# A change to a kernel

A Trainium2 kernel in Tile. Each change is traced through the code before it is run; then its result is given, and at the end why.

## The inputs

From the reference program:

~~~python
D_MODEL = 1024
BATCH = 1
SEQ = 2048
DEPTH = 1
N_META = 16
D_MIX = D_MODEL
D_POOL = D_MIX // 4
POOL_WINDOWS = (2, 4, 8, 16)
POOL_GROUPS = len(POOL_WINDOWS)
POOL_GW = D_POOL // POOL_GROUPS
D_CONV = D_MIX // 4
CONV_K = 31
D_RNN = D_MIX - D_POOL - D_CONV
RG_HEADS = 8
RG_HD = D_RNN // RG_HEADS
RG_CONV_K = 4
RG_C = 8.0
D_IN = D_POOL + 2 * D_CONV + 2 * D_RNN
D_FF = 4 * D_MODEL
EPS = 1e-6
kernel_name = "hymba_pool_conformer_rglru_hybrid"
_drawn_inputs = setup_inputs
def setup_inputs(seed: int = 0) -> dict:
    key = jax.random.key(seed)
    ks = jax.random.split(key, 24)
    f32 = jnp.float32
    L = DEPTH
    def nrm(k, shape, scale):
        return jax.random.normal(k, shape, f32) * scale
    u = jax.random.uniform(ks[15], (L, D_RNN), f32, 0.9, 0.999)
    a0 = u ** (1.0 / RG_C)
    rg_lambda = jnp.log(a0) - jnp.log1p(-a0)
    return {
        "x": nrm(ks[0], (BATCH, SEQ, D_MODEL), 1.0),
        "meta_tokens": nrm(ks[1], (N_META, D_MODEL), 1.0),
        "mix_norm_g": 1.0 + nrm(ks[2], (L, D_MODEL), 0.05),
        "w_in": nrm(ks[3], (L, D_MODEL, D_IN), D_MODEL ** -0.5),
        "pool_w": nrm(ks[4], (L, POOL_GROUPS, POOL_GW, POOL_GW), POOL_GW ** -0.5),
        "pool_scale": 1.0 + nrm(ks[5], (L, D_POOL), 0.1),
        "convb_dw_w": nrm(ks[6], (L, CONV_K, D_CONV), CONV_K ** -0.5),
        "convb_dw_b": nrm(ks[7], (L, D_CONV), 0.02),
        "convb_ln_g": 1.0 + nrm(ks[8], (L, D_CONV), 0.05),
        "convb_ln_b": nrm(ks[9], (L, D_CONV), 0.02),
        "convb_pw_w": nrm(ks[10], (L, D_CONV, D_CONV), D_CONV ** -0.5),
        "rg_conv_w": nrm(ks[11], (L, RG_CONV_K, D_RNN), RG_CONV_K ** -0.5),
        "rg_conv_b": nrm(ks[12], (L, D_RNN), 0.02),
        "rg_w_a": nrm(ks[13], (L, RG_HEADS, RG_HD, RG_HD), RG_HD ** -0.5),
        "rg_b_a": nrm(ks[14], (L, D_RNN), 0.02),
        "rg_w_x": nrm(ks[16], (L, RG_HEADS, RG_HD, RG_HD), RG_HD ** -0.5),
        "rg_b_x": nrm(ks[17], (L, D_RNN), 0.02),
        "rg_lambda": rg_lambda,
        "w_out": nrm(ks[18], (L, D_MIX, D_MODEL), D_MIX ** -0.5),
        "mlp_norm_g": 1.0 + nrm(ks[19], (L, D_MODEL), 0.05),
        "w_up": nrm(ks[20], (L, D_MODEL, D_FF), D_MODEL ** -0.5),
        "w_down": nrm(ks[21], (L, D_FF, D_MODEL), D_FF ** -0.5),
        "final_norm_g": 1.0 + nrm(ks[22], (D_MODEL,), 0.05),
    }
def setup_inputs(seed=0):
    import zlib
    import numpy as np
    out = dict(_drawn_inputs(seed))
    spreads = {}
    factors = {'convb_dw_b': 5.024,
     'convb_ln_g': 3.646,
     'convb_ln_b': 8.0,
     'rg_b_a': 64.0,
     'rg_b_x': 47.266}
    for name, (base, spread) in spreads.items():
        noise = np.random.default_rng([zlib.crc32(name.encode()), seed]).standard_normal(out[name].shape)
        drawn = base * np.exp(spread * noise) if base else spread * noise
        out[name] = __import__('jax').numpy.asarray(drawn.astype(out[name].dtype))
    for name, factor in factors.items():
        out[name] = (out[name] * factor).astype(out[name].dtype)
    return out
~~~

## The kernel

This version passes the check below. Parts that the changes do not touch are left out, as marked.

~~~python
import numpy as np
import concourse.bass as bass
import concourse.bacc as bacc
import concourse.tile as tile
from concourse import mybir
from concourse.bass_utils import run_bass_kernel_spmd
F32 = mybir.dt.float32
F32R = mybir.dt.float32r
AF = mybir.ActivationFunctionType
ALU = mybir.AluOpType
P = 128
D = 1024
KB = D // P
NT = 512
NCH = 4
META = 16
W0 = NT + META
FG = 4
EPS = 1e-6
# ... lines 20 to 30 stand in the diff
    ("rcb", 4), ("cb", 2), ("lng", 2), ("lnb", 2), ("rcw", 16), ("cw", 62),
]
_VOFF = {}
_o = 0
for _n, _c in _VECS:
    _VOFF[_n] = (_o, _c)
    _o += _c
NVEC = _o
_WORDER = (
    [("bv", 0, 2), ("bg", 0, 4), ("bv", 1, 3), ("bg", 1, 5)]
    + [("cx", i, 10 + i) for i in range(4)]
# ... lines 42 to 48 stand in the diff
    from contextlib import ExitStack
    es = ExitStack()
# ... lines 51 to 56 stand in the diff
        return f"{s}_{uid[0]}"
    def t_(tag, cols, bufs, dt=F32):
        shape = [P] + (list(cols) if isinstance(cols, (list, tuple)) else [cols])
        return sb.tile(shape, dt, name=nm(tag), tag=tag, bufs=bufs)
    def ps_main():
        return pm.tile([P, NT], F32, name=nm("pm"), tag="pm")
    def ps_back():
        return pb.tile([P, NT], F32, name=nm("pb"), tag="pb")
    def split(hi, lo, src):
        A.activation(out=hi, in_=src, func=AF.Copy)
        V.tensor_tensor(out=lo, in0=src, in1=hi.bitcast(F32), op=ALU.subtract)
    vec = t_("vec", NVEC, 1)
    nc.sync.dma_start(out=vec, in_=vecs)
    def vc(name, i=0):
        o, _ = _VOFF[name]
        return vec[:, o + i : o + i + 1]
    def vr(name):
        o, n = _VOFF[name]
        return vec[:, o : o + n]
    ones = t_("ones", P, 1, F32R)
    V.memset(ones.bitcast(F32), 1.0)
    eps = t_("eps", 1, 1)
    V.memset(eps, EPS)
    invw = []
# ... lines 81 to 94 stand in the diff
        V.tensor_scalar(out=al, in0=lam, scalar1=-1.0, scalar2=None, op0=ALU.mult)
        V.tensor_scalar(out=m, in0=al, scalar1=0.0, scalar2=None, op0=ALU.max)
        V.tensor_tensor(out=al, in0=al, in1=lam, op=ALU.max)
        A.activation(out=e, in_=al, func=AF.Exp, scale=-1.0)
        V.tensor_scalar(out=den, in0=e, scalar1=2.0, scalar2=None, op0=ALU.add)
        V.reciprocal(den, den)
        V.tensor_tensor(out=w, in0=e, in1=den, op=ALU.mult)
        V.tensor_tensor(out=w2, in0=w, in1=w, op=ALU.mult)
        NTERM = 10
        V.tensor_scalar(out=q, in0=w2, scalar1=1.0 / (2 * NTERM + 1), scalar2=1.0 / (2 * NTERM - 1), op0=ALU.mult, op1=ALU.add)
        for i in range(NTERM - 2, -1, -1):
            V.tensor_tensor(out=q, in0=q, in1=w2, op=ALU.mult)
            V.tensor_scalar(out=q, in0=q, scalar1=1.0 / (2 * i + 1), scalar2=None, op0=ALU.add)
        V.tensor_tensor(out=q, in0=q, in1=w, op=ALU.mult)
        V.scalar_tensor_tensor(out=q, in0=q, scalar=2.0, in1=m, op0=ALU.mult, op1=ALU.add)
        csp = t_("csp", (2, 4), 1)
        V.tensor_scalar(out=csp[:, 0, :], in0=q, scalar1=-8.0, scalar2=None, op0=ALU.mult)
        V.tensor_scalar(out=csp[:, 1, :], in0=q, scalar1=4.0, scalar2=None, op0=ALU.mult)
        cst["csp"] = csp
        yield 2500
    tail_b = [t_(f"tlb{i}", 30, 1) for i in range(2)]
    tail_a = [t_(f"tla{i}", 16, 1) for i in range(2)]
    tail_x = [t_(f"tlx{i}", 3, 1) for i in range(4)]
    state = [t_(f"st{i}", 1, 1) for i in range(4)]
    class Weights:
        def __init__(self, srcs):
            self.srcs = srcs
            self.raw = {}
            self.hl = {}
            self.nd = 0
# ... lines 125 to 155 stand in the diff
            T.matmul(ps, wh, rh, start=(first and q == 0), stop=False)
            T.matmul(ps, wh, rl, start=False, stop=False)
            T.matmul(ps, wl, rh, start=False, stop=(last and q == n - 1))
    def split_new(src):
        n = src.shape[-1]
        hl = t_("hl", (2, W0), HLB, F32R)
        hi, lo = hl[:, 0, :n], hl[:, 1, :n]
        split(hi, lo, src)
        return hi, lo
    def colsum(src):
        n = src.shape[-1]
        hi, lo = split_new(src)
        ps = ps_back()
        T.matmul(ps[:, :n], ones, hi, start=True, stop=False)
        T.matmul(ps[:, :n], ones, lo, start=False, stop=True)
        return ps
    def rsqrt_of(pss, bounds, scale):
        rs = t_("rs", W0, 2)
        for ps, (c0, c1) in zip(pss, bounds):
            A.activation(out=rs[:, c0:c1], in_=ps[:, : c1 - c0], func=AF.Sqrt, bias=eps, scale=scale)
        c0, c1 = bounds[0][0], bounds[-1][1]
        V.reciprocal(rs[:, c0:c1], rs[:, c0:c1])
        return rs
    def add_square(ss, src, c0, c1, first):
# ... lines 180 to 186 stand in the diff
        pass
    ch = []
    for c in range(NCH):
        o = Chunk()
        o.c = c
        o.tw = W0 if c == 0 else NT
        o.off = META if c == 0 else 0
        o.ub, o.cx, o.z, o.ua = {}, {}, {}, {}
        o.y = {}
        o.done = set()
        o.held, o.tiles = [], {}
        ch.append(o)
    def subs_of(o, full=True):
        if o.c == 0:
            return [(0, 264), (264, 528)] if full else [(META, W0)]
        return [(0, NT)]
# ... lines 203 to 230 stand in the diff
        o.rs1 = rsqrt_of(pss, subs_of(o), 1.0 / D)
        yield 0
    def gen_x(o):
        o.x = []
# ... lines 235 to 247 stand in the diff
            o.rs1 = rsqrt_of([colsum(ss[:, :NT])], subs_of(o), 1.0 / D)
            yield 3500
# ... lines 250 to 258 stand in the diff
        for kind, i, t in o.held:
            evac_w(o, kind, i, [t])
# ... lines 261 to 267 stand in the diff
        c, tw = o.c, o.tw
        subs = subs_of(o, kind != "z")
        def scaled(dst, d0):
            base = subs[0][0]
            for ps, (s0, s1) in zip(pss, subs):
                V.tensor_tensor(out=dst[:, d0 + s0 - base : d0 + s1 - base], in0=ps[:, : s1 - s0], in1=o.rs1[:, s0:s1], op=ALU.mult)
# ... lines 274 to 280 stand in the diff
            return
        def get():
            return o.tiles[kind, i] if late else ptile(o, kind, i)
        if kind == "bv":
            o.ub[i] = t = get()
            scaled(t, 30 - o.off)
        elif kind == "bg":
            t = o.ub[i]
            b0 = 30 - o.off
            g = o.tiles[kind, i] if late else t_("s", W0, SBF)
            scaled(g, 0)
            A.activation(out=g[:, :tw], in_=g[:, :tw], func=AF.Sigmoid)
            V.tensor_tensor(out=t[:, b0 : b0 + tw], in0=t[:, b0 : b0 + tw], in1=g[:, :tw], op=ALU.mult)
            if c == 0:
                V.memset(t[:, 0:b0], 0.0)
            else:
                V.tensor_copy(t[:, 0:30], tail_b[i])
            if c < NCH - 1:
                V.tensor_copy(tail_b[i], t[:, 512:542])
            o.done.add(("ub", i))
        elif kind == "cx":
            o.cx[i] = t = get()
# ... lines 303 to 307 left out
            if c < NCH - 1:
                V.tensor_copy(tail_x[i], t[:, tw : tw + 3])
            o.done.add(("cx", i))
        elif kind == "z":
            o.z[i] = t = get()
            scaled(t, 0)
            o.done.add(("z", i))
        else:
            o.ua[i] = t = get()
            scaled(t, META - o.off)
            if c > 0:
                V.tensor_copy(t[:, 0:META], tail_a[i])
            if c < NCH - 1:
                V.tensor_copy(tail_a[i], t[:, NT:W0])
            o.done.add(("ua", i))
    def gen_pool(o, b):
        u = o.ua[b]
        lo_half, up_half = slice(0, 64), slice(64, 128)
        s2 = t_("s", W0, SBF)
        V.tensor_tensor(out=s2[:, 1:W0], in0=u[:, 1:W0], in1=u[:, 0 : W0 - 1], op=ALU.add)
        yield 620
        s4 = t_("s", W0, SBF)
        if b == 0:
            V.tensor_tensor(out=s4[up_half, 3:W0], in0=s2[up_half, 3:W0], in1=s2[up_half, 1 : W0 - 2], op=ALU.add)
            yield 620
        else:
            V.tensor_tensor(out=s4[:, 3:W0], in0=s2[:, 3:W0], in1=s2[:, 1 : W0 - 2], op=ALU.add)
            yield 620
            V.tensor_tensor(out=s2[:, 7:W0], in0=s4[:, 7:W0], in1=s4[:, 3 : W0 - 4], op=ALU.add)
            yield 620
            V.tensor_tensor(out=s4[up_half, 15:W0], in0=s2[up_half, 15:W0], in1=s2[up_half, 7 : W0 - 8], op=ALU.add)
            yield 620
# ... lines 340 to 352 stand in the diff
            o.acc = {}
        o.acc[i] = a
        A.activation(out=a, in_=o.ub[i][:, 0:NT], func=AF.Identity, scale=vc("cw", i * CONVK), bias=vc("cb", i))
        yield 0
        for k in range(1, CONVK):
            V.scalar_tensor_tensor(out=a, in0=o.ub[i][:, k : k + NT], scalar=vc("cw", i * CONVK + k), in1=a, op0=ALU.mult, op1=ALU.add)
            yield 670
        o.done.add(("taps", i))
    def gen_ln(o):
        acc = [o.acc[0], o.acc[1]]
        sq = [o.ub[0], o.ub[1]]
        V.tensor_tensor(out=sq[0][:, :NT], in0=acc[0], in1=acc[1], op=ALU.add)
        ps = colsum(sq[0][:, :NT])
        yield 1250
        for i in range(2):
            V.scalar_tensor_tensor(out=acc[i], in0=ps, scalar=-1.0 / 256.0, in1=acc[i], op0=ALU.mult, op1=ALU.add)
            A.activation(out=sq[i][:, :NT], in_=acc[i], func=AF.Square)
        yield 1250
        V.tensor_tensor(out=sq[0][:, :NT], in0=sq[0][:, :NT], in1=sq[1][:, :NT], op=ALU.add)
        ps = colsum(sq[0][:, :NT])
# ... lines 373 to 393 stand in the diff
        R = slice(0, tw)
        xc = t_("t", W0, TB)
        A.activation(out=xc[:, R], in_=u[:, 0:tw], func=AF.Identity, scale=vc("rcw", i * 4), bias=vc("rcb", i))
        for k in range(1, 4):
            V.scalar_tensor_tensor(out=xc[:, R], in0=u[:, k : k + tw], scalar=vc("rcw", i * 4 + k), in1=xc[:, R], op0=ALU.mult, op1=ALU.add)
            yield 670
        hi, lo = split_new(xc[:, R])
        w = cst["gw"]
        r = t_("t", W0, TB)
        g = t_("t", W0, TB)
        for q, (dst, bias) in enumerate(((r, "ba"), (g, "bx"))):
            for s0, s1 in subs_of(o):
                ps = ps_back()
                o_ = q * 512 + i * P
                mm3(ps[:, : s1 - s0], [(w[:, 0, o_ : o_ + P], w[:, 1, o_ : o_ + P], hi[:, s0:s1], lo[:, s0:s1])])
                A.activation(out=dst[:, s0:s1], in_=ps[:, : s1 - s0], func=AF.Sigmoid, bias=vc(bias, i))
        yield 620
        csp = cst["csp"]
        a = t_("t", W0, TB)
        A.activation(out=a[:, R], in_=r[:, R], func=AF.Exp, scale=csp[:, 0, i : i + 1])
        s = r
        A.activation(out=s[:, R], in_=r[:, R], func=AF.Tanh, scale=csp[:, 1, i : i + 1])
        V.tensor_tensor(out=g[:, R], in0=g[:, R], in1=xc[:, R], op=ALU.mult)
        rt = xc
        A.activation(out=rt[:, R], in_=s[:, R], func=AF.Sqrt)
        yield 620
        V.scalar_tensor_tensor(out=s[:, R], in0=a[:, R], scalar=1.0, in1=s[:, R], op0=ALU.add, op1=ALU.mult)
        A.activation(out=s[:, R], in_=s[:, R], func=AF.Copy, scale=-1.0, bias=1.0)
        yield 660
        V.scalar_tensor_tensor(out=rt[:, R], in0=a[:, R], scalar=1.0, in1=rt[:, R], op0=ALU.add, op1=ALU.mult)
        yield 660
        V.tensor_tensor(out=rt[:, R], in0=rt[:, R], in1=g[:, R], op=ALU.mult)
        yield 620
        V.tensor_tensor_scan(out=u[:, R], data0=s[:, R], data1=rt[:, R], initial=(0.0 if c == 0 else state[i]), op0=ALU.mult, op1=ALU.add)
        if c < NCH - 1:
            V.tensor_copy(state[i], u[:, tw - 1 : tw])
        o.done.add(("rg", i))
        yield 700
    def gen_gelu(o, i):
        z = o.z[i]
        q = t_("s", W0, SBF)
        A.activation(out=q[:, :NT], in_=z[:, :NT], func=AF.Square)
        A.activation(out=q[:, :NT], in_=q[:, :NT], func=AF.Copy, scale=0.044715, bias=1.0)
        V.tensor_tensor(out=q[:, :NT], in0=q[:, :NT], in1=z[:, :NT], op=ALU.mult)
        A.activation(out=q[:, :NT], in_=q[:, :NT], func=AF.Tanh, scale=GELU_C)
        yield 620
        V.scalar_tensor_tensor(out=z[:, :NT], in0=q[:, :NT], scalar=1.0, in1=z[:, :NT], op0=ALU.add, op1=ALU.mult)
        o.done.add(("gelu", i))
        yield 660
    def gen_gate(o, i):
        z, hs = o.z[i], o.cx[i]
        V.scalar_tensor_tensor(out=z[:, :NT], in0=z[:, :NT], scalar=0.5, in1=hs[:, o.off : o.off + NT], op0=ALU.mult, op1=ALU.mult)
        o.y[4 + i] = z[:, :NT]
        yield 670
    class Lane:
# ... lines 449 to 451 left out
        def step(self, done):
            while True:
                if self.cur is None:
                    for n, (cond, make) in enumerate(self.todo):
                        if cond <= done:
                            self.cur = make()
                            self.todo.pop(n)
# ... lines 459 to 465 left out
        def empty(self):
            return self.cur is None and not self.todo
    class Mix:
        def __init__(self, o):
            self.o = o
            rest = []
            for i in range(4):
                rest.append(({("cx", i)}, lambda i=i: gen_rg(o, i)))
                if i % 2 == 1:
                    rest.append(({("ua", i // 2)}, lambda i=i: gen_pool(o, i // 2)))
            for i in range(4):
                rest.append(({("z", i)}, lambda i=i: gen_gelu(o, i)))
                rest.append(({("rg", i), ("gelu", i)}, lambda i=i: gen_gate(o, i)))
            self.lanes = [
                Lane([({("ub", 0)}, lambda: gen_taps(o, 0)), ({("taps", 0), ("taps", 1)}, lambda: gen_ln(o))]),
                Lane([({("ub", 1)}, lambda: gen_taps(o, 1))]),
                Lane(rest),
            ]
            if o.c == 1:
                self.lanes.append(Lane([(set(), lambda: gen_late(o))]))
            self.turn = 0
        def step(self):
# ... lines 488 to 492 left out
            while seen != len(self.o.done):
                seen = len(self.o.done)
                for n in [want] + [m for m in range(len(self.lanes)) if m != want]:
                    v = self.lanes[n].step(self.o.done)
                    if v is not None:
                        self.turn += 1
                        return v
            return None
        def empty(self):
            return all(l.empty() for l in self.lanes)
    def gen_ysplit(o, n=KB):
        o.u = {}
        while len(o.u) < KB:
            ready = [k for k in o.y if k not in o.u]
            if not ready:
                yield None
                continue
            k = ready[0]
            hl = b_tile()
            split(hl[:, 0, :NT], hl[:, 1, :NT], o.y[k])
            o.u[k] = hl
            yield 620
# ... lines 515 to 552 stand in the diff
        if g == FG - 1:
            if j == 0 and s0 == 0:
                o.ssf = t_("ss", W0, 2)
            add_square(o.ssf, h, s0, s1, j == 0)
    def gen_final(o, s0, s1):
        rs = rsqrt_of([colsum(o.ssf[:, s0:s1])], [(s0, s1)], 1.0 / D)
        yield 3300
        for k in range(KB):
            h = o.h[k][:, s0:s1]
            V.scalar_tensor_tensor(out=h, in0=h, scalar=vc("gf", k), in1=rs[:, s0:s1], op0=ALU.mult, op1=ALU.mult)
            nc.sync.dma_start(out=out[o.c, k, :, s0:s1], in_=h)
            yield 660
    urgent = []
    mixes = []
    def step():
        while urgent:
            try:
                v = next(urgent[0])
                if v is not None:
                    return v
                break
            except StopIteration:
                urgent.pop(0)
        while mixes:
            v = mixes[0].step()
            if v is None and mixes[0].empty():
                mixes.pop(0)
# ... lines 580 to 583 left out
    def pump(budget):
        credit[0] = min(credit[0], 0) + budget
        while credit[0] > 0:
            v = step()
            if v is None:
                break
            credit[0] -= v
    def need(g):
        while g in urgent:
            try:
                if next(urgent[0]) is None:
                    step_mix = mixes[0].step()
                    assert step_mix is not None or mixes[0].empty()
            except StopIteration:
                urgent.pop(0)
    def need_mix():
        while mixes:
            if mixes[0].step() is None:
                assert mixes[0].empty()
                mixes.pop(0)
    full = (0, NT)
    items = []
    for b in range(14):
        items.append(("W", 0, b, full))
        if b >= 4:
            items.append(("W", 1, b, full))
    items.append(("W", 1, 2, full))
    items.extend(("O", 0, j, full) for j in range(KB))
# ... lines 612 to 618 stand in the diff
            elif c == 2:
                items.extend(down[:4])
                items.extend(("O", 3, j, full) for j in range(KB))
                items.extend(down[4:])
            else:
                for half in ((0, 256), (256, 512)):
                    items.extend(("D", c, g * KB + j, half) for j in range(KB))
# ... lines 626 to 647 stand in the diff
    gn = {c: gen_norm2(ch[c]) for c in range(NCH)}
    next(gx[0])
    mixes.append(Mix(ch[0]))
    for n, it in enumerate(items):
        kind, c, j, (s0, s1) = it
        o = ch[c]
        if kind == "W":
            need(gx[c])
        elif kind == "O" and j == 0:
            if c == 0:
                urgent.append(gy[0])
            need(gy[c])
            need_mix()
# ... lines 661 to 671 stand in the diff
                pss = mm_tile(w, o.x, subs_of(o, wk != "z"))
                for _ in gx[0]:
                    pass
# ... lines 675 to 691 stand in the diff
            ps = mm_tile(w, o.f, [(s0, s1)])[0]
            evac_d(o, j // KB, j % KB, ps, s0, s1)
            if j == FG * KB - 1:
# ... lines 695 to 701 stand in the diff
def _blockdiag(w):
    n = w.shape[0] // 2
    r = np.zeros((P, n, P), w.dtype)
    for i in range(n):
        r[:64, i, :64] = w[2 * i]
        r[64:, i, 64:] = w[2 * i + 1]
    return r
def _chan(v):
    return np.ascontiguousarray(np.reshape(v, (-1, P)).T)
def _layout(inputs):
    a = {k: np.asarray(v) for k, v in inputs.items()}
    x = a["x"][0]
    first = np.concatenate([a["meta_tokens"], x[:NT]], axis=0)
    x0 = first.T.reshape(KB, P, W0)
    xr = x[NT:].reshape(NCH - 1, NT, KB, P).transpose(0, 2, 3, 1)
    def wt(w):
        k, m = w.shape
        return w.reshape(k // P, P, m // P, P).transpose(2, 1, 0, 3).reshape(m // P, P, (k // P) * P)
    w_down = a["w_down"][0].reshape(FG, KB, P, KB, P).transpose(0, 3, 2, 1, 4).reshape(FG, KB, P, D)
    cw = a["convb_dw_w"][0]
    rcw = a["rg_conv_w"][0]
    cols = {
        "g1": _chan(a["mix_norm_g"][0]), "g2": _chan(a["mlp_norm_g"][0]), "gf": _chan(a["final_norm_g"]),
        "psc": _chan(a["pool_scale"][0]), "lam": _chan(a["rg_lambda"][0]), "ba": _chan(a["rg_b_a"][0]),
        "bx": _chan(a["rg_b_x"][0]), "rcb": _chan(a["rg_conv_b"][0]), "cb": _chan(a["convb_dw_b"][0]),
        "lng": _chan(a["convb_ln_g"][0]), "lnb": _chan(a["convb_ln_b"][0]),
        "rcw": rcw.reshape(4, 4, P).transpose(2, 1, 0).reshape(P, 16),
        "cw": cw.reshape(CONVK, 2, P).transpose(2, 1, 0).reshape(P, 2 * CONVK),
# ... lines 730 to 748 stand in the diff
        build(nc, tc, *args, out)
    return nc
def kernel(**inputs):
    arrs = _layout(inputs)
    nc = _program()
    r = run_bass_kernel_spmd(nc, [{"d_" + n: v for n, v in arrs.items()}], core_ids=[0])
    y = r.results[0]["d_out"]
    return np.ascontiguousarray(y.transpose(0, 3, 1, 2)).reshape(1, NCH * NT, D)
~~~

## The check

Each version is built for the chip and then run in the instruction-level simulator with its race detector on. The run must end, and the outputs must be finite and agree with the reference within bounds. A version can fail by a data race, a semaphore race, a deadlock, NaN or inf, wrong values, a read of memory that it has not written, or a refusal by the build. The simulator fills memory that was never written with NaN and refuses most reads of bytes that still belong to an earlier tile. Tile gives a tile its slot at its first write; tiles of one tag take their slots in the order in which the code first writes them, while other ready work may be reordered; a deadlock over slots is found when the kernel is built. The race detector takes semaphore waits and drains, with what follows from them, as order. Queue order serves between TensorE's matmuls and transposes, except in the row-tile case below; on another engine it does not order a compute instruction's write after an earlier compute instruction's read, whatever the distance. It also counts as data races, when nothing orders them, two engines on one PSUM bank and 32-partition quadrant, reads included; two matmuls from different row tiles of one tiling mode into one bank and quadrant; and two Pool instructions in which different Q7 cores both read or both write the same 16 partitions, the cores being counted from each operand's start partition. A wait on an engine's compute instruction covers its earlier compute instructions. Most reads of SBUF or PSUM bytes last written under another tensor's name are refused, padding included.

## Change 1, to the kernel above

~~~diff
--- before.py
+++ after.py
@@ -20,11 +20,19 @@
 CONVK = 31
 HLB = 1
 TB = 5
+HB = 14
+NU = D * 4 // (2 * P)
+WR = 4
+WH = 5
+FR = 4
+LA_SPLIT = 2
+LA_DMA = 6
 SBF = 3
 PAT0 = (0,1,2,2)
 PAT1 = (0,1,2)
 BUD0 = 5000
-BUD1 = 2000
+BUD_U = 150
+BUD_D = 3000
 GELU_C = 0.7978845608028654
 _VECS = [
     ("g1", 8), ("g2", 8), ("gf", 8), ("psc", 2), ("lam", 4), ("ba", 4), ("bx", 4),
@@ -42,7 +50,7 @@
     + [("ua", i, i) for i in range(2)]
     + [("z", i, 6 + i) for i in range(4)]
 )
-def build(nc, tc, x0, xr, w_in, w_out, w_up, w_down, vecs, gates, pools, pws, out):
+def build(nc, tc, x0, xr, w_in, w_out, w_fold, w_up, w_down, vecs, gates, pools, pws, out):
     V = nc.vector
     A = nc.scalar
     T = nc.tensor
@@ -51,6 +59,7 @@
     sb = es.enter_context(tc.tile_pool(name="sb", bufs=1))
     pm = es.enter_context(tc.tile_pool(name="pm", bufs=5, space=bass.MemoryType.PSUM))
     pb = es.enter_context(tc.tile_pool(name="pb", bufs=3, space=bass.MemoryType.PSUM))
+    dp = es.enter_context(tc.tile_pool(name="dp", bufs=1, space=bass.MemoryType.DRAM))
     uid = [0]
     def nm(s):
         uid[0] += 1
@@ -81,14 +90,74 @@
     for b, (w0, w1) in enumerate(((2, 4), (8, 16))):
         invw.append((1.0 / w0, 1.0 / w1))
     cst = {}
+    wo_fold = dp.tile([KB, P, 512], F32, name="wo_fold", tag="wo_fold")
+    sums = [dp.tile([P, 2048], F32, name=f"sums_{u}", tag=f"sums_{u}") for u in range(NU)]
+    def w_raw(src):
+        n = src.shape[-1]
+        t = t_("wr", 512, WR)[:, :n]
+        nc.sync.dma_start(out=t, in_=src)
+        return t
+    def split_to(hi, lo, raw, scale=None):
+        if scale is None:
+            split(hi, lo, raw)
+        else:
+            A.activation(out=hi, in_=raw, func=AF.Copy, scale=scale)
+            V.scalar_tensor_tensor(out=lo, in0=raw, scalar=scale, in1=hi.bitcast(F32), op0=ALU.mult, op1=ALU.subtract)
+    def w_tile(raw, scale=None):
+        t = t_("wh", (2, 512), WH, F32R)
+        split_to(t[:, 0], t[:, 1], raw, scale)
+        return t
+    def gen_fold():
+        pl, pw = b_tile(), b_tile()
+        r1, r2 = w_raw(pools), w_raw(pws)
+        split(pl[:, 0, :256], pl[:, 1, :256], r1)
+        split(pw[:, 0, :512], pw[:, 1, :512], r2)
+        yield 1300
+        def store(ps, k, nh):
+            t = t_("s", W0, SBF)[:, :NT]
+            A.activation(out=t, in_=ps, func=AF.Copy)
+            nc.sync.dma_start(
+                out=wo_fold[nh * 4 : nh * 4 + 4, :, k * P : (k + 1) * P].rearrange("j p c -> p j c"),
+                in_=t.rearrange("p (j c) -> p j c", j=4),
+            )
+        for nh in range(2):
+            for b in range(2):
+                w = w_tile(w_raw(w_fold[b][:, nh * 512 : nh * 512 + 512]), vc("psc", b))
+                ps = ps_back()
+                mm3(ps, [(pl[:, 0, b * P : (b + 1) * P], pl[:, 1, b * P : (b + 1) * P], w[:, 0], w[:, 1])])
+                store(ps, b, nh)
+                yield 750
+            pss = [ps_back() for _ in range(2)]
+            for j in range(2):
+                w = w_tile(w_raw(w_fold[2 + j][:, nh * 512 : nh * 512 + 512]))
+                for i in range(2):
+                    m0 = j * 256 + i * P
+                    mm3(pss[i], [(pw[:, 0, m0 : m0 + P], pw[:, 1, m0 : m0 + P], w[:, 0], w[:, 1])], j == 0, j == 1)
+                yield 700
+            for i in range(2):
+                store(pss[i], 2 + i, nh)
+            yield 0
+    def gen_sums(u):
+        a11, a12, a21, a22 = (t_(t, W0, n)[:, :512] for t, n in (("s", SBF), ("t", TB), ("t", TB), ("s", SBF)))
+        for t, m, c0 in ((a21, 1, 0), (a22, 1, 512), (a11, 0, 0), (a12, 0, 512)):
+            nc.sync.dma_start(out=t, in_=w_up[2 * u + m][:, c0 : c0 + 512])
+        yield 0
+        V.tensor_tensor(out=a22, in0=a21, in1=a22, op=ALU.add)
+        V.tensor_tensor(out=a21, in0=a11, in1=a21, op=ALU.subtract)
+        nc.sync.dma_start(out=sums[u][:, 1536:2048], in_=a22)
+        nc.sync.dma_start(out=sums[u][:, 1024:1536], in_=a21)
+        yield 1400
+        V.tensor_tensor(out=a11, in0=a22, in1=a11, op=ALU.subtract)
+        V.tensor_tensor(out=a12, in0=a12, in1=a11, op=ALU.subtract)
+        nc.sync.dma_start(out=sums[u][:, 0:512], in_=a11)
+        nc.sync.dma_start(out=sums[u][:, 512:1024], in_=a12)
+        yield 1400
     def load_consts():
-        for name, src, cols in (("gw", gates, 1024), ("pw", pws, 512), ("pl", pools, 256)):
-            raw = t_("wr", 1024, 3)
-            nc.sync.dma_start(out=raw[:, :cols], in_=src)
-            hl = t_("c_" + name, (2, cols), 1, F32R)
-            split(hl[:, 0, :], hl[:, 1, :], raw[:, :cols])
-            cst[name] = hl
-            yield 1500
+        hl = t_("c_gw", (2, 1024), 1, F32R)
+        for c0 in (0, 512):
+            split(hl[:, 0, c0 : c0 + 512], hl[:, 1, c0 : c0 + 512], w_raw(gates[:, c0 : c0 + 512]))
+        cst["gw"] = hl
+        yield 1500
         lam = vr("lam")
         s = t_("sp", (8, 4), 1)
         al, e, den, w, w2, q, m = (s[:, i, :] for i in range(7))
@@ -125,31 +194,34 @@
             self.ns = 0
         def dma(self, n):
             while self.nd < min(n, len(self.srcs)):
-                t = t_("wr", 1024, 3)
-                nc.sync.dma_start(out=t, in_=self.srcs[self.nd])
-                self.raw[self.nd] = t
+                self.raw[self.nd] = w_raw(self.srcs[self.nd]())
                 self.nd += 1
         def split(self, n):
             while self.ns < min(n, len(self.srcs)):
                 self.dma(self.ns + 1)
-                raw = self.raw.pop(self.ns)
-                hls = []
-                for q in range(2):
-                    hl = t_("wh", (2, 512), 5, F32R)
-                    split(hl[:, 0], hl[:, 1], raw[:, q * 512 : (q + 1) * 512])
-                    hls.append(hl)
-                self.hl[self.ns] = hls
+                self.hl[self.ns] = w_tile(self.raw.pop(self.ns))
                 self.ns += 1
+        def ahead(self, n):
+            self.split(n + LA_SPLIT)
+            self.dma(n + LA_DMA)
+    PRODS = ((0, 0), (0, 1), (1, 0))
     def mm_tile(w, rhs, subs):
         pss = [ps_main() for _ in subs]
         for k in range(KB):
-            for j, (a, b) in enumerate(((0, 0), (0, 1), (1, 0))):
+            for j, (a, b) in enumerate(PRODS):
                 for ps, (s0, s1) in zip(pss, subs):
                     T.matmul(
                         ps[:, : s1 - s0], w[k // 4][:, a, (k % 4) * P : (k % 4 + 1) * P], rhs[k][:, b, s0:s1],
                         start=(k == 0 and j == 0), stop=(k == KB - 1 and j == 2),
                     )
         return pss
+    def mm_block(ps, w, op, first=True):
+        for k in range(4):
+            for j, (a, b) in enumerate(PRODS):
+                T.matmul(
+                    ps, w[:, a, k * P : (k + 1) * P], op[k // 2][:, b, (k % 2) * 256 : (k % 2) * 256 + 256],
+                    start=(first and k == 0 and j == 0), stop=(k == 3 and j == 2),
+                )
     def mm3(ps, pairs, first=True, last=True):
         n = len(pairs)
         for q, (wh, wl, rh, rl) in enumerate(pairs):
@@ -180,7 +252,7 @@
         if first:
             A.activation(out=ss[:, c0:c1], in_=src, func=AF.Square)
         else:
-            sq = t_("m", W0, 2)
+            sq = t_("fr", W0, FR)
             A.activation(out=sq[:, c0:c1], in_=src, func=AF.Square)
             V.tensor_tensor(out=ss[:, c0:c1], in0=ss[:, c0:c1], in1=sq[:, c0:c1], op=ALU.add)
     class Chunk:
@@ -203,28 +275,28 @@
     def a_tile():
         return t_("U", (2, NT), 8, F32R)
     def b_tile():
-        return t_("H", (2, W0), 8, F32R)
+        return t_("H", (2, W0), HB, F32R)
     def gen_x0(o):
         o.x = []
         tw = o.tw
         raws = []
         for k in range(KB):
-            raw = t_("xr", W0, 3) if k < 3 else t_("t", W0, TB)
+            raw = t_("s", W0, SBF) if k < 3 else t_("t", W0, TB)
             nc.sync.dma_start(out=raw, in_=x0[k])
             raws.append(raw)
             if k == 0:
-                wts.dma(1)
+                wts.dma(2)
         for k in range(KB):
             hl = b_tile()
             if k == 0:
-                wts.split(1)
+                wts.split(2)
             A.activation(out=hl[:, 0, :], in_=raws[k], func=AF.Copy, scale=vc("g1", k))
             V.scalar_tensor_tensor(out=hl[:, 1, :], in0=raws[k], scalar=vc("g1", k), in1=hl[:, 0, :].bitcast(F32), op0=ALU.mult, op1=ALU.subtract)
             o.x.append(hl)
         yield 0
         pss = [ps_back() for _ in subs_of(o)]
         for k in range(KB):
-            sq = t_("m", W0, 2)
+            sq = t_("fr", W0, FR)
             A.activation(out=sq, in_=raws[k], func=AF.Square)
             for ps, (s0, s1) in zip(pss, subs_of(o)):
                 T.matmul(ps[:, : s1 - s0], ones.bitcast(F32), sq[:, s0:s1], start=(k == 0), stop=(k == KB - 1))
@@ -235,13 +307,12 @@
         if o.c > 1:
             ss = t_("ss", W0, 2)
         for k in range(KB):
-            raw = t_("xr", W0, 3)[:, :NT]
+            hl = a_tile()
+            raw = t_("xr", NT, 2)
             nc.sync.dma_start(out=raw, in_=xr[o.c - 1, k])
-            hl = a_tile()
-            A.activation(out=hl[:, 0, :], in_=raw, func=AF.Copy, scale=vc("g1", k))
-            V.scalar_tensor_tensor(out=hl[:, 1, :], in0=raw, scalar=vc("g1", k), in1=hl[:, 0, :].bitcast(F32), op0=ALU.mult, op1=ALU.subtract)
             if o.c > 1:
                 add_square(ss, raw, 0, NT, k == 0)
+            split_to(hl[:, 0], hl[:, 1], raw, vc("g1", k))
             o.x.append(hl)
             yield 1300
         if o.c > 1:
@@ -250,9 +321,9 @@
     def gen_late(o):
         ss = t_("ss", W0, 2)
         for k in range(KB):
-            raw = t_("xr", W0, 3)
-            nc.sync.dma_start(out=raw[:, :NT], in_=xr[o.c - 1, k])
-            add_square(ss, raw[:, :NT], 0, NT, k == 0)
+            raw = t_("xr", NT, 2)
+            nc.sync.dma_start(out=raw, in_=xr[o.c - 1, k])
+            add_square(ss, raw, 0, NT, k == 0)
             yield 620
         o.rs1 = rsqrt_of([colsum(ss[:, :NT])], subs_of(o), 1.0 / D)
         yield 3500
@@ -261,7 +332,7 @@
             yield 700
     def ptile(o, kind, i):
         if o.c == 0:
-            return t_("h", 542, 12)
+            return t_("H", 542, HB) if kind == "z" else t_("h", 542, 10)
         cols, bufs = {"bv": (542, 2), "cx": (531, 4), "z": (NT, 4), "ua": (W0, 2)}[kind]
         return t_("P" + kind, cols, bufs)
     def evac_w(o, kind, i, pss):
@@ -274,7 +345,7 @@
         late = c == 1
         if late and pss[0] is not None and not hasattr(o, "rs1"):
             d0 = {"bv": 30, "cx": 3, "z": 0, "ua": META, "bg": 0}[kind]
-            t = t_("h", 542, 12) if kind == "bg" else ptile(o, kind, i)
+            t = t_("h", 542, 10) if kind == "bg" else ptile(o, kind, i)
             A.activation(out=t[:, d0 : d0 + NT], in_=pss[0], func=AF.Copy)
             o.held.append((kind, i, t[:, d0 : d0 + NT]))
             o.tiles[kind, i] = t
@@ -340,13 +411,7 @@
         V.scalar_tensor_tensor(out=u[lo_half, META:W0], in0=s2[lo_half, META:W0], scalar=invw[b][0], in1=u[lo_half, META:W0], op0=ALU.mult, op1=ALU.subtract)
         V.scalar_tensor_tensor(out=u[up_half, META:W0], in0=s4[up_half, META:W0], scalar=invw[b][1], in1=u[up_half, META:W0], op0=ALU.mult, op1=ALU.subtract)
         yield 1300
-        hi, lo = split_new(u[:, META:W0])
-        ps = ps_back()
-        w = cst["pl"]
-        mm3(ps, [(w[:, 0, b * P : (b + 1) * P], w[:, 1, b * P : (b + 1) * P], hi, lo)])
-        A.activation(out=u[:, META:W0], in_=ps, func=AF.Copy, scale=vc("psc", b))
         o.y[b] = u[:, META:W0]
-        yield 620
     def gen_taps(o, i):
         a = t_("ca", NT, 2)
         if not hasattr(o, "acc"):
@@ -373,21 +438,13 @@
         yield 1250
         rs = rsqrt_of([ps], [(0, NT)], 1.0 / 256.0)
         yield 3300
-        w = cst["pw"]
-        pss = [ps_back() for _ in range(2)]
         for i in range(2):
             V.tensor_tensor(out=acc[i], in0=acc[i], in1=rs[:, :NT], op=ALU.mult)
             A.activation(out=acc[i], in_=acc[i], func=AF.Identity, scale=vc("lng", i), bias=vc("lnb", i))
             A.activation(out=sq[i][:, :NT], in_=acc[i], func=AF.Sigmoid)
             V.tensor_tensor(out=acc[i], in0=acc[i], in1=sq[i][:, :NT], op=ALU.mult)
-            hi, lo = split_new(acc[i])
-            for j in range(2):
-                m0 = i * 256 + j * P
-                mm3(pss[j], [(w[:, 0, m0 : m0 + P], w[:, 1, m0 : m0 + P], hi, lo)], i == 0, i == 1)
-        for j in range(2):
-            A.activation(out=o.ub[j][:, 30:542], in_=pss[j], func=AF.Copy)
-            o.y[2 + j] = o.ub[j][:, 30:542]
-        yield 3700
+            o.y[2 + i] = acc[i]
+        yield 2500
     def gen_rg(o, i):
         c, tw = o.c, o.tw
         u = o.cx[i]
@@ -515,38 +572,114 @@
     def htile(o, j):
         if o.c == NCH - 1 and j >= 4:
             return t_("Pcx", 531, 4)
-        return t_("h", 542, 12)
+        if o.c == NCH - 1 and j >= 2:
+            return t_("Pua", W0, 2)
+        return t_("h", 542, 10)
     def evac_o(o, j, ps):
         if j == 0:
             o.h = []
             o.ss2 = t_("ss", W0, 2)
-        raw = t_("xr", W0, 3)
-        nc.sync.dma_start(out=raw[:, :NT], in_=(x0[j, :, META:W0] if o.c == 0 else xr[o.c - 1, j]))
+        raw = t_("xr", NT, 2)
+        nc.sync.dma_start(out=raw, in_=(x0[j, :, META:W0] if o.c == 0 else xr[o.c - 1, j]))
         h = htile(o, j)
-        V.tensor_tensor(out=h[:, :NT], in0=ps, in1=raw[:, :NT], op=ALU.add)
+        V.tensor_tensor(out=h[:, :NT], in0=ps, in1=raw, op=ALU.add)
         add_square(o.ss2, h[:, :NT], 0, NT, j == 0)
         o.h.append(h)
     def gen_norm2(o):
         rs = rsqrt_of([colsum(o.ss2[:, :NT])], [(0, NT)], 1.0 / D)
         yield 3300
-        o.u2 = []
-        for k in range(KB):
-            n = t_("s", W0, SBF)
-            V.scalar_tensor_tensor(out=n[:, :NT], in0=o.h[k][:, :NT], scalar=vc("g2", k), in1=rs[:, :NT], op0=ALU.mult, op1=ALU.mult)
-            hl = b_tile()
-            split(hl[:, 0, :NT], hl[:, 1, :NT], n[:, :NT])
-            o.u2.append(hl)
-            yield 1300
-    def evac_u(o, j, ps):
-        if j == 0:
-            o.f = []
-        r = t_("m", W0, 2)[:, :NT]
-        A.activation(out=r, in_=ps, func=AF.Relu)
-        hl = a_tile()
-        A.activation(out=r, in_=r, func=AF.Square)
-        V.tensor_copy(hl[:, 0, :], r)
-        V.tensor_tensor(out=hl[:, 1, :], in0=r, in1=hl[:, 0, :].bitcast(F32), op=ALU.subtract)
-        o.f.append(hl)
+        o.u2 = ops = {n: [b_tile(), b_tile()] for n in ("B11", "T2", "T3", "T1", "B21", "T4", "B22")}
+        free = [("s", SBF)] * SBF + [("t", TB)] * TB
+        def norm(p, khalf, thalf):
+            tag, n = free.pop()
+            dst = t_(tag, W0, n)[:, :NT]
+            c0 = thalf * 256
+            for q in range(2):
+                k = khalf * 4 + p * 2 + q
+                V.scalar_tensor_tensor(
+                    out=dst[:, q * 256 : q * 256 + 256], in0=o.h[k][:, c0 : c0 + 256], scalar=vc("g2", k),
+                    in1=rs[:, c0 : c0 + 256], op0=ALU.mult, op1=ALU.mult,
+                )
+            return dst
+        def sub(dst, x, y):
+            V.tensor_tensor(out=dst, in0=x, in1=y, op=ALU.subtract)
+        def put(n, p, raw):
+            t = ops[n][p]
+            split(t[:, 0, :NT], t[:, 1, :NT], raw)
+        b11, b12, t1, b22, t2 = [], [], [], [], []
+        for p in range(2):
+            b11.append(norm(p, 0, 0))
+            put("B11", p, b11[p])
+            yield 1700
+        for p in range(2):
+            b12.append(norm(p, 0, 1))
+            sub(b11[p], b12[p], b11[p])
+            t1.append(b11[p])
+            yield 1700
+        for p in range(2):
+            b22.append(norm(p, 1, 1))
+            t2.append(t_(*(lambda g: (g[0], W0, g[1]))(free.pop()))[:, :NT])
+            sub(t2[p], b22[p], t1[p])
+            put("T2", p, t2[p])
+            yield 2400
+        for p in range(2):
+            sub(b12[p], b22[p], b12[p])
+            put("T3", p, b12[p])
+            yield 1400
+        free += [("s", SBF)] * SBF + [("t", TB)] * TB
+        for p in range(2):
+            put("T1", p, t1[p])
+            yield 700
+        for p in range(2):
+            b21 = norm(p, 1, 0)
+            put("B21", p, b21)
+            sub(t2[p], b21, t2[p])
+            put("T4", p, t2[p])
+            yield 3000
+        for p in range(2):
+            put("B22", p, b22[p])
+        yield 1400
+    def up_unit(o, u, h0):
+        fa, fb = a_tile(), a_tile()
+        o.f += [fa, fb]
+        ra, rb = t_("fr", W0, FR)[:, :NT], t_("fr", W0, FR)[:, :NT]
+        lft, rgt = slice(0, 256), slice(256, 512)
+        order = ("B11", "T2", "T3", "T1", "B21", "T4", "B22")
+        nxt = [h0]
+        def product(ps, first=True):
+            h = nxt[0]
+            nxt[0] += 1
+            wts.ahead(h)
+            mm_block(ps[:, :256], wts.hl.pop(h), o.u2[order[h - h0]], first)
+        def q_tile():
+            return t_("q", 256, 4)
+        pa = ps_main()
+        product(pa)
+        p1 = q_tile()
+        A.activation(out=p1, in_=pa[:, :256], func=AF.Copy)
+        pp = ps_main()
+        product(pp)
+        q = q_tile()
+        V.tensor_tensor(out=q, in0=pp[:, :256], in1=p1, op=ALU.add)
+        pd = ps_main()
+        product(pd)
+        q7 = q_tile()
+        V.tensor_tensor(out=q7, in0=pd[:, :256], in1=q, op=ALU.add)
+        pc = ps_main()
+        product(pc)
+        V.tensor_tensor(out=rb[:, rgt], in0=pc[:, :256], in1=q7, op=ALU.add)
+        product(pa, False)
+        A.activation(out=ra[:, lft], in_=pa[:, :256], func=AF.Relu)
+        product(pd, False)
+        V.tensor_tensor(out=rb[:, lft], in0=pd[:, :256], in1=q, op=ALU.add)
+        product(pc, False)
+        V.tensor_tensor(out=ra[:, rgt], in0=pc[:, :256], in1=q, op=ALU.add)
+        A.activation(out=rb, in_=rb, func=AF.Relu)
+        A.activation(out=ra[:, rgt], in_=ra[:, rgt], func=AF.Relu)
+        for f, r in ((fb, rb), (fa, ra)):
+            A.activation(out=f[:, 0], in_=r, func=AF.Square)
+            A.activation(out=r, in_=r, func=AF.Square)
+            V.tensor_tensor(out=f[:, 1], in0=r, in1=f[:, 0].bitcast(F32), op=ALU.subtract)
     def evac_d(o, g, j, ps, s0, s1):
         h = o.h[j][:, s0:s1]
         V.tensor_tensor(out=h, in0=h, in1=ps[:, : s1 - s0], op=ALU.add)
@@ -612,7 +745,7 @@
     items.extend(("W", 1, b, full) for b in (3, 0, 1))
     for c in range(NCH):
         for g in range(FG):
-            items.extend(("U", c, g * KB + j, full) for j in range(KB))
+            items.extend(("U", c, g * 4 + j, full) for j in range(4))
             down = [("D", c, g * KB + j, full) for j in range(KB)]
             if g < FG - 1 or c < 2:
                 items.extend(down)
@@ -626,22 +759,31 @@
         if c < 2:
             items.extend(("O", c + 1, j, full) for j in range(KB))
             items.extend(("W", c + 2, b, full) for b in range(14))
-    def source(it):
+    def sources(it):
         kind, c, j, _ = it
+        if kind == "U":
+            m1, m2, s = w_up[2 * j], w_up[2 * j + 1], sums[j]
+            aps = (
+                (m1, 0), (s, 0), (s, 1024), (s, 1536), (m1, 512), (m2, 512), (s, 512),
+            )
+            return ("U", j), [lambda a=a, c0=c0: a[:, c0 : c0 + 512] for a, c0 in aps]
         if kind == "W":
-            return ("W", _WORDER[j][2]), w_in[_WORDER[j][2]]
-        if kind == "O":
-            return ("O", j), w_out[j]
-        if kind == "U":
-            return ("U", j), w_up[j]
-        return ("D", j), w_down[j // KB, j % KB]
+            a = w_in[_WORDER[j][2]]
+        elif kind == "D":
+            a = w_down[j // KB, j % KB]
+        else:
+            return ("O", j), [lambda: wo_fold[j], lambda: w_out[j]]
+        return (kind, a.offset if hasattr(a, "offset") else j, j), [lambda a=a, c0=c0: a[:, c0 : c0 + 512] for c0 in (0, 512)]
     srcs, windex, last = [], [], None
     for it in items:
-        key, ap = source(it)
+        key, aps = sources(it)
+        if it[0] == "W":
+            key = ("W", _WORDER[it[2]][2])
         if key != last:
-            srcs.append(ap)
+            first = len(srcs)
+            srcs.extend(aps)
             last = key
-        windex.append(len(srcs) - 1)
+        windex.append(first)
     wts = Weights(srcs)
     gx = {c: (gen_x if c else gen_x0)(ch[c]) for c in range(NCH)}
     gy = {c: gen_ysplit(ch[c]) for c in range(NCH)}
@@ -661,11 +803,11 @@
         elif kind == "U":
             need(gn[c])
         wi = windex[n]
-        wts.dma(wi + 3)
-        wts.split(wi + 2)
-        w = wts.hl[wi]
-        if n + 1 == len(items) or windex[n + 1] != wi:
-            wts.hl.pop(wi)
+        if kind != "U":
+            wts.ahead(wi)
+            w = [wts.hl[wi], wts.hl[wi + 1]]
+            if n + 1 == len(items) or windex[n + 1] != wi:
+                del wts.hl[wi], wts.hl[wi + 1]
         if kind == "W":
             wk, i, _ = _WORDER[j]
             if n == 0:
@@ -675,17 +817,24 @@
                 evac_w(o, wk, i, pss)
                 urgent.append(gx[1])
                 urgent.append(load_consts())
+                urgent.append(gen_fold())
                 continue
             evac_w(o, wk, i, mm_tile(w, o.x, subs_of(o, wk != "z")))
         elif kind == "O":
             evac_o(o, j, mm_tile(w, o.u, [full])[0])
+            if j == 0 and c == 0:
+                urgent.extend(gen_sums(u) for u in range(4))
             if j == KB - 1:
                 urgent.append(gn[c])
         elif kind == "U":
-            evac_u(o, j % KB, mm_tile(w, o.u2, [full])[0])
+            if j % 4 == 0:
+                o.f = []
+            up_unit(o, j, wi)
             if j == 0 and c + 1 < NCH:
                 mixes.append(Mix(ch[c + 1]))
-            if j == FG * KB - 1 and c + 1 < NCH:
+            if c == 0 and j % 4 == 3 and j < NU - 1:
+                urgent.extend(gen_sums(u) for u in range(j + 1, j + 5))
+            if j == NU - 1 and c + 1 < NCH:
                 need_mix()
                 urgent.append(gy[c + 1])
         else:
@@ -695,7 +844,7 @@
                 urgent.append(gen_final(o, s0, s1))
                 if c + 2 < NCH:
                     urgent.append(gx[c + 2])
-        pump(BUD1 if kind in 'UD' else BUD0)
+        pump({"U": BUD_U, "D": BUD_D}.get(kind, BUD0))
     while step() is not None:
         pass
     es.close()
@@ -730,19 +879,20 @@
     }
     vecs = np.concatenate([cols[n] for n, _ in _VECS], axis=1)
     gates = np.concatenate([_blockdiag(a["rg_w_a"][0]), _blockdiag(a["rg_w_x"][0])], axis=1).reshape(P, 1024)
-    pools = _blockdiag(a["pool_w"][0]).reshape(P, 256)
-    pws = a["convb_pw_w"][0].reshape(2, P, 256).transpose(1, 0, 2).reshape(P, 512)
+    pools = _blockdiag(a["pool_w"][0].transpose(0, 2, 1)).reshape(P, 256)
+    pws = a["convb_pw_w"][0].T.reshape(2, P, 256).transpose(1, 0, 2).reshape(P, 512)
+    w_out = a["w_out"][0]
     arrs = {
-        "x0": x0, "xr": xr, "w_in": wt(a["w_in"][0]), "w_out": wt(a["w_out"][0]), "w_up": wt(a["w_up"][0]),
+        "x0": x0, "xr": xr, "w_in": wt(a["w_in"][0]), "w_out": wt(w_out[512:]), "w_fold": w_out[:512].reshape(4, P, D), "w_up": wt(a["w_up"][0]),
         "w_down": w_down, "vecs": vecs, "gates": gates, "pools": pools, "pws": pws,
     }
     return {k: np.ascontiguousarray(v) for k, v in arrs.items()}
 _SHAPES = {
-    "x0": (KB, P, W0), "xr": (NCH - 1, KB, P, NT), "w_in": (14, P, D), "w_out": (KB, P, D), "w_up": (32, P, D),
+    "x0": (KB, P, W0), "xr": (NCH - 1, KB, P, NT), "w_in": (14, P, D), "w_out": (KB, P, 512), "w_fold": (4, P, D), "w_up": (32, P, D),
     "w_down": (FG, KB, P, D), "vecs": (P, NVEC), "gates": (P, 1024), "pools": (P, 256), "pws": (P, 512),
 }
 def _program():
-    nc = bacc.Bacc("TRN2", target_bir_lowering=False, num_devices=1)
+    nc = bacc.Bacc("TRN2", target_bir_lowering=False, num_devices=1, dynamic_dma_scratch_size=1024)
     args = [nc.dram_tensor("d_" + n, list(s), F32, kind="ExternalInput").ap() for n, s in _SHAPES.items()]
     out = nc.dram_tensor("d_out", [NCH, KB, P, NT], F32, kind="ExternalOutput").ap()
     with tile.TileContext(nc) as tc:
~~~

### Trace

1. The diff, hunk by hunk.
 - Constants: HB=14, WR=4, WH=5, FR=4, LA_SPLIT=2, LA_DMA=6, and split budgets.
 - `build` gains `w_fold`. A DRAM pool `dp` holds `wo_fold` and 16 `sums` tiles.
 - `w_raw` (tag "wr", 512 columns, 4 slots), `w_tile` (tag "wh", 5 slots), `gen_fold` and `gen_sums` are new. `load_consts` keeps only the gates.
 - `Weights` now holds half tiles, with `ahead`. `mm_block` is new.
 - Tag changes: "m" becomes "fr"; "xr" becomes (NT, 2); "h" goes 12 to 10; z of chunk 0 moves to "H".
 - `gen_pool` and `gen_ln` lose their matmuls.
 - `gen_norm2` makes seven operand pairs, and `up_unit` runs seven products on "pm" banks and "q" tiles.
 - `sources`, `windex`, the main loop, host layout, shapes and DMA scratch size follow.

2. Seven-product algebra. `gen_sums` gives S2=A21+A22-A11, S4=A12-S2, S3=A11-A21, S1=A21+A22, stored at columns 0, 512, 1024 and 1536. `gen_norm2` gives T1=B12-B11, T2=B22-T1, T3=B22-B12, T4=B21-T2. The sources list pairs A11·B11, S2·T2, S3·T3, S1·T1, A12·B21, A22·T4, S4·B22. Then q=P(S2T2)+P(A11B11), and q7=q+S3T3. Right top is q+S1T1+S4B22; right bottom is q7+S1T1; left bottom is q7+A22T4; left top is A11B11+A12B21. `rb[:, lft]` reads pd, which holds S3T3+A22T4, plus q. All four blocks agree with Winograd's form, so the values are sound.

3. PSUM in `up_unit`. Does a later `product(pa, False)` wipe or lose data? `start=(first and k == 0 and j == 0)` is false for it. The Trainium skill's PSUM page says a matmul without `first_mm` adds where the bit is set. Only pa's own matmuls touch that bank, since each "pm" tile is one bank. Four live tiles against five slots. The ACT read of pa into p1 sits between, and Tile orders it. Closed.

4. "H" and scratch tags in `gen_norm2`. Operands take 14 tiles, equal to HB. `free` holds 3 s and 5 t; the first phase pops t five times and s three times, eight live. The second `free` serves two b21 tiles from "t", whose oldest holders are b11[0] and b11[1], last read by `put("T1", ...)` before. The mixes are empty while `gn` runs, since `need_mix` precedes the O items and a new Mix is appended only after U j=0. Closed.

5. DRAM reads before writes. `lambda: wo_fold[j]` is evaluated in `dma`, at most six sources ahead. `gen_fold` has about 7100 units of yields and enters `urgent` at item 0; a pump of 5000 follows each later W item, and the first O item is item 25, so the stores are traced long before. `sums` for units 0 to 3 are appended at O j=0, with seven O pumps left before the U items; these cover 4 × 2800 units. Closed.

6. Slots of "wr". `ahead(n)` runs `split(n + 2)` and `dma(n + 6)`. After it, sources up to n+1 are split and sources n+2 to n+5 are loaded but unsplit. That is four raw tiles held, and WR is 4. For the wts stream alone this rotates: the next split frees a slot, then the next DMA takes it. Does any other user of "wr" come in between? `load_consts` and `gen_fold` do, both run from `pump`.

7. When `gen_fold` runs, by hand. Item 0 (W,0,0) has windex 0: split 0,1, loads to 5; it appends gx[1], load_consts, gen_fold, then `continue`. Item 1 has windex 2, pump 5000: four gx[1] steps of 1300, credit -200. Item 2, windex 4: credit 4800, four more, -400. Item 3, windex 6: `ahead(6)` splits 6,7 and loads to 11, so 8, 9, 10, 11 are held. Credit 4600: gx[1] ends, load_consts 1500 and 2500, then gen_fold's first yield 1300 with r1, r2. Credit -700. Item 4, windex 8: `ahead(8)` splits 8 and 9, loads 12 and 13; then pump traces gen_fold's first w_fold step.

8. First writes in code order from item 3 on. "wr": 8, 9, 10, 11, gate half 1, gate half 2, r1, r2, 12, 13, then w_fold piece f0. "wh": 6, 7, 8, 9, then F0 (the split of f0) and the other seven `w_fold` splits, then 10.

9. Do the gate halves, r1 and r2 hang? Gate half 1 waits for raw 8, freed by the split into wh 8. That split is later in code, but nothing ahead of it in "wh" order needs gate half 1; its readers write c_gw. Other ready work may be moved forward, so it proceeds. r1 and r2 write "H" tiles, and pass in turn through the two freed slots. Then 12 and 13 take them. This part closes.

10. Does f0 get a slot? Now 10, 11, 12 and 13 hold all four. f0's DMA is the first write of f0, so it needs one of these released. A release needs every reader of the tile. The readers of raw 10 are in `self.hl[self.ns] = w_tile(self.raw.pop(self.ns))` for source 10, which is traced at a later item; 11, 12 and 13 come later still. The split of 10 first writes wh tile 10. In "wh" order, F0 stands before it: `w = w_tile(w_raw(w_fold[b]...), vc("psc", b))` was traced at item 4. F0's first write is an ACT copy reading f0.

11. So f0 waits for raw 10's release, which waits for wh 10's first write, which may not precede F0's first write, which reads f0. The loop has four links, and "wr" has no free slot. The count of "wh" slots does not matter, because order, not room, holds wh 10 back. Could scheduling change it? Tiles of one tag are first written in code order, so neither f0 can fall behind raw 10's release nor wh 10 overtake F0. Could gen_fold meet fewer held raws? Every W item calls `ahead(wi)` before `pump`, so it always meets four. Item 5 (W,1,4) shares windex 8 and does not change the picture.

12. Other places, briefly. In `gen_sums`, two "t" and two "s" tiles are taken together; a suspended `gen_rg` holding xc, r and g leaves two of five "t", which is just enough. `up_unit` draws two "fr" and three "q" of four each and releases them within the unit. Host transposes of pool_w and convb_pw_w match the stationary form needed to fold into w_out. None of these fails.

13. Weighing. The cycle between "wr" and "wh" follows from slot order on every schedule and is met while slots are being allocated, before any value is computed. No other fault was found. The forecast is a deadlock over slots, found in the build.

Verdict before the run: it deadlocks (chance of passing: 8 in 100).

### Result

The version deadlocked.

~~~text
DeadlockException: Deadlock detected!
Tile xr_320_1995 (needed by I-1996, InstDMACopy from kernel.py::583) is waiting for a slot of tag 'xr' of pool 'sb' (bufs=2); all of that tag's slots are held by xr_289_1849, xr_304_1921.
Tile wr_107_604 (needed by I-605, InstDMACopy from kernel.py::98) is waiting for a slot of tag 'wr' of pool 'sb' (bufs=4); all of that tag's slots are held by wr_102_545, wr_103_547, wr_86_426, wr_87_428.
If the tiles on a line above must be live at the same time, raise bufs= for their tag or give some of them another tag.
  line 903, in kernel: nc = _program()
  line 898, in _program: with tile.TileContext(nc) as tc:
~~~

## Trying a fix

Steps 10 and 11 found this fault. In the message, wr_107_604 is f0; wr_86_426 and wr_87_428 are raws 10 and 11, wr_102_545 and wr_103_547 raws 12 and 13. The xr line likely follows, from `evac_o` awaiting unfinished `wo_fold`.

~~~diff
--- before.py
+++ after.py
@@ -93,7 +93,7 @@
     wo_fold = dp.tile([KB, P, 512], F32, name="wo_fold", tag="wo_fold")
     sums = [dp.tile([P, 2048], F32, name=f"sums_{u}", tag=f"sums_{u}") for u in range(NU)]
-    def w_raw(src):
+    def w_raw(src, tag="wr", bufs=WR):
         n = src.shape[-1]
-        t = t_("wr", 512, WR)[:, :n]
+        t = t_(tag, 512, bufs)[:, :n]
         nc.sync.dma_start(out=t, in_=src)
         return t
@@ -123,5 +123,5 @@
         for nh in range(2):
             for b in range(2):
-                w = w_tile(w_raw(w_fold[b][:, nh * 512 : nh * 512 + 512]), vc("psc", b))
+                w = w_tile(w_raw(w_fold[b][:, nh * 512 : nh * 512 + 512], "xr", 2), vc("psc", b))
                 ps = ps_back()
                 mm3(ps, [(pl[:, 0, b * P : (b + 1) * P], pl[:, 1, b * P : (b + 1) * P], w[:, 0], w[:, 1])])
@@ -130,5 +130,5 @@
             pss = [ps_back() for _ in range(2)]
             for j in range(2):
-                w = w_tile(w_raw(w_fold[2 + j][:, nh * 512 : nh * 512 + 512]))
+                w = w_tile(w_raw(w_fold[2 + j][:, nh * 512 : nh * 512 + 512], "xr", 2))
                 for i in range(2):
                     m0 = j * 256 + i * P
~~~

The eight `w_fold` pieces rotate through the two "xr" slots, which `gx[1]` has finished with and `evac_o` needs only later. F0 no longer waits for raw 10, so "wh" can follow code order. No space is added, whereas a fifth "wr" slot costs 2048 bytes per partition. The risk is a later fault this one hid: `gen_sums` may meet four "t" tiles of `gen_rg`, but those drain without new ones. Chance of passing: 82 in 100.

The patched version stopped with an error in the simulator.

~~~text
RuntimeError: I-2501: start=False matmul into pm_412_2412 outside an open accumulation group in that PSUM bank (none started, already stopped, or the data belongs to another group): missing start=True?
~~~

### A second try, on top of the first

The first fault is gone: the build finished, and a fault that the deadlock hid now shows. Its place is `up_unit`, the printed code with `start=False` after a finished group. For pa, the first `mm_block` ends with `stop=(k == 3 and j == 2)`, so its group is closed. `product(pa, False)` then opens none, and the simulator refuses it. Step 3 looked only at the chip's bits. `product(pd, False)` and `product(pc, False)` repeat the slip. A repair can give each product a group of its own. This is chosen because every read then follows a stop. It must add the earlier halves back from SBUF: p1 for pa, q7 = q + S3T3 for pd, and q + S1T1, saved in `ra[:, rgt]`, for pc.

~~~diff
--- before.py
+++ after.py
@@ -669,12 +669,13 @@
         product(pc)
         V.tensor_tensor(out=rb[:, rgt], in0=pc[:, :256], in1=q7, op=ALU.add)
-        product(pa, False)
-        A.activation(out=ra[:, lft], in_=pa[:, :256], func=AF.Relu)
-        product(pd, False)
-        V.tensor_tensor(out=rb[:, lft], in0=pd[:, :256], in1=q, op=ALU.add)
-        product(pc, False)
         V.tensor_tensor(out=ra[:, rgt], in0=pc[:, :256], in1=q, op=ALU.add)
+        product(pa)
+        V.tensor_tensor(out=ra[:, lft], in0=pa[:, :256], in1=p1, op=ALU.add)
+        product(pd)
+        V.tensor_tensor(out=rb[:, lft], in0=pd[:, :256], in1=q7, op=ALU.add)
+        product(pc)
+        V.tensor_tensor(out=ra[:, rgt], in0=pc[:, :256], in1=ra[:, rgt], op=ALU.add)
         A.activation(out=rb, in_=rb, func=AF.Relu)
-        A.activation(out=ra[:, rgt], in_=ra[:, rgt], func=AF.Relu)
+        A.activation(out=ra, in_=ra, func=AF.Relu)
         for f, r in ((fb, rb), (fa, ra)):
             A.activation(out=f[:, 0], in_=r, func=AF.Square)
~~~

Each of the seven products now starts and stops its own group, and each bank is read only after a stop; Tile makes the second product into a bank wait for those reads. The four output blocks keep the sums of step 2. No tile is added: p1, q and q7 hold three of four "q" slots, ra and rb two of four "fr" slots. What remains is a fault later in the run, which neither message has reached, such as a bound on the values. Chance of passing: 85 in 100.

The patched version passed the check.

The run confirms both edits together: no slot deadlock, every product in its own group, values within bounds; it was not run on a chip. The first cures the deadlock. The second cures the refusal for the check, and gives up accumulating in pa, pd and pc: two more Vector adds, one fewer ScalarE Relu. `first` in `product` and `mm_block` now stays `True`, a leftover.

## Why change 1 failed

The first rule comes from Tile's own terms: tiles of one tag get slots in the order of their first writes, and a slot frees only after the last access to its tile. With two tags shared by two streams, those orders can close a cycle. Before the change `load_consts` also drew "wr", but wrote `c_` tiles and never "wh", so no reader in the look-ahead stood behind it.

The second rule is the simulator's, as its message gives it: a `start=False` matmul called as in this kernel needs an open accumulation group in its bank, and a stop ends that group. The Trainium skill's page on PSUM describes the chip differently: `last_mm` has no effect, and such a matmul adds where the bit is set. So there the check alone objected. Before the change the U products went through `mm_tile`, which takes fresh banks and stops each group once, after its last matmul.

On a chip. The build stops while the instructions are being ordered, so no program exists and nothing reaches a chip.

The trace in hindsight. Steps 10 and 11 decided the deadlock.

Step 1, "lose their matmuls": `gen_ln` loses only the `pw` matmuls. It still calls `colsum`, which runs matmuls with `ones`.

Step 3, "Closed": right about the chip's bits, but the simulator also asks for an open group, and `stop=(k == 3 and j == 2)` had ended it. So step 13's "No other fault was found" missed a second refusal, which showed once the build finished.

Step 5, "seven O pumps left": the append comes before the pump of `j == 0`, so eight O pumps and three W pumps follow. The closing still holds.

Step 8, "from item 3 on", lists raws 8 and 9: they are loaded at item 2, where `windex` is 4 and `dma(10)` runs.

Step 12, "holding xc, r and g leaves two of five": this holds at the `yield 620` before `a = t_("t", W0, TB)`, but that line takes one more, so at the next `yield` four are live and one is left. After `a` it draws no further "t" tile, so the readers of those four do not wait for `gen_sums`, and the step's conclusion still stands, as the patched version's pass agrees.

To carry over. When a helper draws from two tags that a look-ahead stream also uses in sequence, write out the first-write order of both tags and check whether the helper's tile can need a slot whose reader is queued behind it in the other tag. For PSUM, also list each bank's start and stop flags: a `start=False` matmul called as in this kernel and outside an open group, as after a stop with no new start, is refused by the check even where the chip would add.
